# A change to a kernel

A Trainium2 kernel in Tile. Each change is traced through the code before it is run; then its result is given, and at the end why.

## The inputs

From the reference program:

~~~python
D_MODEL = 1024
BATCH = 1
SEQ = 256
DEPTH = 2
N_MIXERS = 2
N_MLA_LAYERS = (DEPTH + 1) // 2
N_DIL_LAYERS = DEPTH // 2
MLA_HEADS = 16
MLA_NOPE = 64
MLA_ROPE = 32
MLA_QK = MLA_NOPE + MLA_ROPE
MLA_V = 64
Q_LORA = 3 * D_MODEL // 8
KV_LORA = D_MODEL // 4
MLA_IN = Q_LORA + KV_LORA + MLA_ROPE
ROPE_THETA = 10000.0
Q_BLOCK = 128
DIL_GROUPS = ((128, 1), (512, 4), (2048, 16))
N_DIL_GROUPS = len(DIL_GROUPS)
DIL_HEADS = 16
DIL_HEAD_DIM = 64
DIL_IN = N_DIL_GROUPS * 3 * DIL_HEADS * DIL_HEAD_DIM
N_BUCKETS = 32
MAX_DISTANCE = 1024
D_FF = 4 * D_MODEL
N_MOD = 6
EPS = 1e-6
DEPTH_2 = 1
CHUNK = 64
MIX_WIDTH = D_MODEL
LRU_WIDTH = MIX_WIDTH // 2
LRU_BLOCKS = 8
LRU_BLOCK = LRU_WIDTH // LRU_BLOCKS
CONV_WIDTH = 4
LRU_C = 8.0
ATT_WIDTH = MIX_WIDTH - LRU_WIDTH
ATT_HEADS = 8
ATT_HEAD_DIM = ATT_WIDTH // ATT_HEADS
LEFT_CHUNKS = 8
BAND_CHUNKS = LEFT_CHUNKS + 1
REL_CLIP = 128
MEM_LEN = 256
MEM_HEADS = 4
MEM_HEAD_DIM = D_MODEL // MEM_HEADS
PEER_HEADS = 8
N_KEYS = 128
def setup_inputs(seed=0):
    out = dict(first_inputs(seed))
    for name, value in second_inputs(seed + 1).items():
        if name != "x":
            out[name + "_2"] = value
    return out
def setup_inputs(seed=0):
    import zlib
    import numpy as np
    out = dict(_drawn_inputs(seed))
    spreads = {}
    factors = {'norm_mix': 4.784,
     'mla_g_qa': 8.0,
     'mla_g_kva': 3.97,
     'mla_g_q': 8.0,
     'mla_g_k': 8.0,
     'dil_g_q': 8.0,
     'dil_g_k': 8.0,
     'rel_bias': 2.779,
     'conv_b_2': 2.688,
     'gate_a_b_2': 8.0,
     'gate_x_b_2': 8.0,
     'norm_grp_a_2': 3.547,
     'norm_grp_b_2': 3.643,
     'norm_cross_2': 8.0,
     'norm_mem_2': 8.0,
     'norm_ffn_2': 23.756,
     'norm_final_2': 7.937}
    for name, (base, spread) in spreads.items():
        noise = np.random.default_rng([zlib.crc32(name.encode()), seed]).standard_normal(out[name].shape)
        drawn = base * np.exp(spread * noise) if base else spread * noise
        out[name] = jnp.asarray(drawn.astype(out[name].dtype))
    for name, factor in factors.items():
        out[name] = (out[name] * factor).astype(out[name].dtype)
    return out
~~~

## The kernel

This version passes the check below. Parts that the changes do not touch are left out, as marked.

~~~python
import itertools
import math
from contextlib import ExitStack, nullcontext
import numpy as np
import concourse.bass as bass
import concourse.tile as tile
from concourse import mybir
from concourse._compat import with_exitstack
F32 = mybir.dt.float32
F32R = mybir.dt.float32r
BF = mybir.dt.bfloat16
F16 = mybir.dt.float16
# ... lines 13 to 17 left out
T = 256
D = 1024
# ... lines 20 to 35 left out
def _consts():
# ... lines 37 to 40 left out
    c["b64"] = b
# ... lines 42 to 84 left out
def layout(inp):
# ... lines 86 to 92 left out
    cols, off, n = {}, {}, 0
    for l in range(2):
        cols[f"ada_b{l}"] = _col(i["ada_b"][l])
        cols[f"norm_mix{l}"] = _col(i["norm_mix"][l])
        cols[f"norm_mlp{l}"] = _col(i["norm_mlp"][l])
    cols["g_qa"] = _col(i["mla_g_qa"][0])
    cols["g_kva"] = _col(i["mla_g_kva"][0])
    for s in "qk":
        g = i[f"mla_g_{s}"][0]
        cols[f"g_{s}n"] = np.tile(g[:64], 2)[:, None]
        cols[f"g_{s}r"] = np.tile(g[64:], 4)[:, None]
        cols[f"dg_{s}"] = np.tile(i[f"dil_g_{s}"][0], (1, 2)).T
    cols["norm_mix2"] = _col(i["norm_mix_2"][0])
    cols["conv_w"] = i["conv_w_2"][0].reshape(4, 4, 128).transpose(2, 0, 1).reshape(128, 16)
    for s in ("conv_b", "gate_a_b", "gate_x_b", "lru_lambda", "norm_grp_a", "norm_grp_b",
              "norm_cross", "norm_mem", "norm_ffn"):
        cols[s] = _col(i[s + "_2"][0])
    arr = list(cols.values())
    o["cols"] = np.concatenate(arr, axis=1)
# ... lines 112 to 176 left out
def _coloff():
    widths = [("ada_b0", 48), ("norm_mix0", 8), ("norm_mlp0", 8), ("ada_b1", 48), ("norm_mix1", 8),
              ("norm_mlp1", 8), ("g_qa", 3), ("g_kva", 2), ("g_qn", 1), ("g_qr", 1), ("dg_q", 3),
              ("g_kn", 1), ("g_kr", 1), ("dg_k", 3), ("norm_mix2", 8), ("conv_w", 16), ("conv_b", 4),
# ... lines 181 to 190 left out
def program(ctx: ExitStack, tc, I, out, co, stop=None):
# ... lines 192 to 201 left out
    tmp = pre.enter_context(pool("tmp"))
    K = cst.tile([128, CONST.shape[1]], F32, name="const")
    C = cst.tile([128, I["cols"].shape[1]], F32, name="cols")
    K2 = pk.tile([128, CONST2.shape[1]], F32, name="const2")
    ONES = {}
# ... lines 207 to 210 left out
    k2 = lambda n: ONES[n] if n in ONES else K2[:, COFF2[n][0]:COFF2[n][0] + COFF2[n][1]]
    cc = lambda n, j=0, w=1: C[:, co[n][0] + j:co[n][0] + j + w]
# ... lines 213 to 244 left out
    def lin(ps, w, X, m, kcs=1, p=None, aside=iter(())):
        if p is None:
            p = ps.tile([128, X[0].shape[2]], F32, name="acc")
        for c in range(kcs):
            H, L = slab(w[m * kcs + c])
            next(aside, None)
            for k in range(8):
                s = slice(128 * k, 128 * k + 128)
                kk = 8 * c + k
                mm3(p, (H[:, s], L[:, s]), (X[0][:, kk], X[1][:, kk]), kk == 0, kk == 8 * kcs - 1)
        return p
    def lin_tok(ps, w, X, emit, perm=None, kts=8, ns=2):
# ... lines 257 to 272 left out
    def rsqrt(r, p, tp=None, kept=lambda i: i):
        n, w = p.shape
        tp = tp or tmp
        h = tp.tile([128, w], F32, name="rs_h", bufs=2)[:n]
        t = tp.tile([128, w], F32, name="rs_t", bufs=2)[:n]
        nc.scalar.activation(h, p, AF.Ln, bias=kc("eps")[:n])
        nc.scalar.activation(h, h, AF.Exp, bias=kc("lnh")[:n], scale=-0.5)
        nc.scalar.activation(t, h, AF.Square, scale=2.0)
        kept(nc.vector.scalar_tensor_tensor(t, p, EPS, t, op0=OP.add, op1=OP.mult))
        kept(nc.vector.scalar_tensor_tensor(r, t, 3.0, h, op0=OP.subtract, op1=OP.mult, reverse0=True))
        return r
# ... lines 284 to 291 left out
    def rstd_of(ps, sqs, ones, n=None, r=None):
# ... lines 293 to 295 left out
        return rsqrt(tmp.tile([128, T], F32, name="rstd", bufs=2) if r is None else r, p)
    def square(v):
        sq = tmp.tile([128, T], F32, name="sq", bufs=3)
        nc.scalar.activation(sq, v, AF.Square)
        return sq
    def sums(tiles, n):
        acc = tmp.tile([128, T], F32, name="ssq", bufs=2)
        nc.scalar.activation(acc, tiles(0), AF.Square)
        for k in range(1, n - 1):
            nc.gpsimd.tensor_tensor(acc, acc, square(tiles(k)), op=OP.add)
        return acc, square(tiles(n - 1))
    def pair(w=T):
        return [act.tile([128, 8, w], F32R, name="h" + s) for s in "HL"]
    def split(X, k, v, view=lambda v: v):
# ... lines 310 to 312 left out
    def normed(tiles, n, r, g, X, k0=0, shift=None):
        for k in range(n):
            h = tmp.tile([128, T], F32, name="hn", bufs=3)
            nc.vector.scalar_tensor_tensor(h, tiles(k), g(k), r, op0=OP.mult, op1=OP.mult)
            if shift is not None:
                h2 = tmp.tile([128, T], F32, name="hs", bufs=3)
                nc.scalar.activation(h2, h, AF.Identity, bias=shift(k))
                h = h2
            split(X, k0 + k, h)
        return X
    xt = lambda k: x[:, k]
    xsq = []
    def x_squares(m):
        if m == 0:
            xsq[:] = [tmp.tile([128, T], F32, name="ssq", bufs=2)]
            nc.scalar.activation(xsq[0], x[:, 0], AF.Square)
        elif m < 7:
            nc.gpsimd.tensor_tensor(xsq[0], xsq[0], square(x[:, m]), op=OP.add)
        else:
            xsq.append(square(x[:, 7]))
# ... lines 333 to 336 left out
    def shifts(l, half, X, k=0, n=8):
        c = 24 * half + k
        v = MOD[l][:, c:c + n, None].to_broadcast([128, n, 2])
        split([p[:, k:k + n, T:].rearrange("p a b -> p () a b") for p in X], 0, v)
    def residual(ps, w, X, gate=None, kcs=1, aside=iter(()), nxt=None):
        for m in range(8):
            p = lin(ps, w, X, m, kcs, aside=aside)
# ... lines 344 to 348 left out
            if nxt is not None:
                gained(nxt[0], m, nxt[1](m))
    def x_rstd(pn, cols=True, r=None):
        r = rstd_of(pn, xsq, k2("o1024"), r=r)
        return (r, columns(pn, r)) if cols else r
    def columns(pn, r):
        rc = tmp.tile([128, 2], F32, name="rc", bufs=2)
# ... lines 356 to 364 left out
    def evict(o, p):
        alt[0] += 1
        if alt[0] % 2:
            nc.scalar.activation(o, p, AF.Copy)
        else:
            nc.vector.tensor_copy(o, p)
    cond = ada_pool.tile([128, 1024], F32, name="cond")
    MOD = [pk.tile([128, 48], F32, name=f"mod{l}") for l in range(2)]
    GA = [pk.tile([128, 16], F32, name=f"ga{l}") for l in range(2)]
    def silu_c(mp, ps):
# ... lines 375 to 383 left out
        for n in range(2):
# ... lines 385 to 387 left out
            evict(cond[:, 512 * n:512 * n + 512], p.rearrange("p a b -> p (a b)"))
    def ada_tile(l, j, pool_too=False, tp=None, bufs=2, behind=False):
        raw = (tp or ada_pool).tile([128, 1024], F32, name="araw", bufs=bufs)
        (late if behind else dma)(raw, I["adaT"][l, j])
        if pool_too:
            nc.gpsimd.tensor_tensor(raw, raw, cond, op=OP.mult)
            nc.scalar.activation(raw, raw, AF.Copy, accum_out=MOD[l][:, j:j + 1])
            return
        nc.vector.tensor_tensor_reduce(raw, raw, cond, scale=1.0, scalar=0.0, op0=OP.mult, op1=OP.add,
                                       accum_out=MOD[l][:, j:j + 1])
    def ada_end(l, part):
        s = slice(8 * part, 8 * part + 8)
        nc.vector.tensor_add(MOD[l][:, s], MOD[l][:, s], cc(f"ada_b{l}", 8 * part, 8))
        if part % 3 == 1:
            n = ("norm_mix", "norm_mlp")[part // 3]
            o = slice(8 * (part // 3), 8 * (part // 3) + 8)
            nc.vector.scalar_tensor_tensor(GA[l][:, o], MOD[l][:, s], 1.0, cc(f"{n}{l}", 0, 8),
                                           op0=OP.add, op1=OP.mult)
    def ada_part(l, parts, pool_of=2, *where):
        for part in parts:
            for j in range(8 * part, 8 * part + 8):
                ada_tile(l, j, j % pool_of == 0, *where)
            ada_end(l, part)
    def ada_steps(l, parts, pool_of=2):
        for part in parts:
            for j in range(8 * part, 8 * part + 8):
                ada_tile(l, j, j % pool_of == 0, behind=True)
                if j % 8 == 7:
                    ada_end(l, part)
                yield
    def mod_normed(l, half):
        with pool("psn", space=PS) as pn:
            r = rstd_of(pn, xsq, k2("o1024"))
        return normed(xt, 8, r, lambda k: GA[l][:, 8 * half + k:8 * half + k + 1], pair(),
                      shift=lambda k: MOD[l][:, 24 * half + k:24 * half + k + 1])
    def gate_col(l, half):
        return lambda m: MOD[l][:, 24 * half + 16 + m:24 * half + 17 + m]
    def shifted(l, half):
        X = pair(T + 2)
        shifts(l, half, X)
        return X, lambda k: GA[l][:, 8 * half + k:8 * half + k + 1]
    def joined(o, p, r, f):
        t = tmp.tile([128, T], F32, name="hn", bufs=3)
        c = tmp.tile([128, 1], F32, name="sh", bufs=4)
        nc.vector.tensor_mul(t, p[:, :T], r)
        nc.scalar.activation(c, p[:, T:T + 1], AF.Copy)
        nc.scalar.activation(o, t, f, bias=c)
        return o
    def mlp(l, X, aside=iter(()), g=None):
        with pool("mlp") as mp, pool("psm", 4, space=PS) as ps:
            hid = [mp.tile([128, 32, T], F32R, name="hid" + s, bufs=1) for s in "HL"]
            def up(m, p):
                v = joined(tmp.tile([128, T], F32, name="hs", bufs=3), p, r, AF.Relu)
                nc.gpsimd.tensor_tensor(v, v, v, op=OP.mult)
                split(hid, m, v)
            pend = []
            for m in range(32):
                pend.append((m, lin(ps, I[f"w1_{l}"], X, m)))
                if m == 0:
                    r = x_rstd(ps, cols=False)
                if m > 0:
# ... lines 449 to 455 stand in the diff
        PT = ps.tile([128, 2, T], F32, name=tag, bufs=bufs)
        pt = mp.tile([128, 2, T], F32, name="pt", bufs=2)
        for b, t in blocks:
            nc.tensor.transpose(PT[:, b, 128 * t:128 * t + 128], P[:, t, 128 * b:128 * b + 128], ident)
        if (1, 0) in blocks:
            nc.scalar.activation(pt, PT, AF.Copy)
        else:
            nc.scalar.activation(pt[:, 0], PT[:, 0], AF.Copy)
            nc.scalar.activation(pt[:, 1, 128:], PT[:, 1, 128:], AF.Copy)
        return pt
    def add_max(o, a, b, mx):
        nc.vector.tensor_tensor_reduce(o, a, b, scale=1.0, scalar=-3.0e38, op0=OP.add, op1=OP.max, accum_out=mx)
    def merged(a, b):
        for x in a:
            yield
            next(b, None)
            yield
        yield from b
    opair = {}
    def attend(ps, mp, P, h, vcols, done, tag="PT", bufs=2):
        pt = transposed(ps, mp, P, tag=tag, bufs=bufs)
        i = h % 2
        if i == 0:
            opair[0] = ps.tile([128, T], F32, name="o", bufs=1)
        o = opair[0]
        for b in range(2):
            nc.tensor.matmul(o[64 * i:64 * i + 64], vcols(b), pt[:, b], start=b == 0, stop=b == 1)
        if i == 1:
            done(h // 2, o)
    def softmax(P, S, scale=None, cols=None):
        mx = tmp.tile([128, 2], F32, name="mx", bufs=4)
        ng = tmp.tile([128, 2], F32, name="ng", bufs=4)
        su = tmp.tile([128, 2], F32, name="sums", bufs=4)
        nc.vector.reduce_max(mx, S, axis=AX.X)
        if cols is None:
            nc.vector.tensor_scalar(ng, mx, -scale, None, op0=OP.mult)
        else:
            nc.vector.tensor_mul(ng, mx, cols[1])
        for b in range(2):
            nc.scalar.activation(P[:, b], S[:, b], AF.Exp, bias=ng[:, b:b + 1],
                                 scale=scale if cols is None else cols[0][:, b:b + 1],
                                 accum_out=su[:, b:b + 1])
        nc.vector.reciprocal(su, su)
        for b in range(2):
            nc.vector.tensor_scalar(P[:, b], P[:, b], su[:, b:b + 1], None, op0=OP.mult)
    def halves(v, w, p=None):
        n = v.shape[0]
        H, L = (p.tile([n, w], F32R, name="r8" + s, bufs=2) if p else tmp.tile([128, w], F32R, name="hn" if s == "H" else "hs", bufs=3)[:n]
# ... lines 504 to 511 left out
    def rope_tables(start):
# ... lines 513 to 518 left out
        for nm, quarter in (("sin", 0.0), ("cos", 0.25)):
            kf = tmp.tile([128, T], F32, name="hn", bufs=3)
# ... lines 521 to 538 left out
    def mla(sin, cos, X, r):
        with pool("mla") as mp:
# ... lines 541 to 543 left out
            with pool("mlap") as lp, pool("psacc", 5, space=PS) as pa, pool("psss", space=PS) as ps:
                def rope(o, a, b):
                    t1 = tmp.tile([128, T], F32, name="hn", bufs=3)
                    t2 = tmp.tile([128, T], F32, name="hs", bufs=3)
# ... lines 548 to 555 left out
                def aside(n):
# ... lines 557 to 564 left out
                for m in (3, 4, 0, 1, 2):
                    aside(PL[0])
                    joined(lat[:, m], lin(pa, w, X, m), r, AF.Identity)
                    if m == 4:
                        rl = rstd_of(pa, [square(lat[:, 3]), square(lat[:, 4])], k2("o256"))
                        normed(lambda k: lat[:, 3 + k], 2, rl, lambda k: cc("g_kva", k), XK)
                pr = [joined(lp.tile([128, T], F32, name="rotn", bufs=4), lin(pa, w, X, m), r, AF.Identity) for m in (5, 6)]
                rope(kr, *pr)
                rl = rstd_of(pa, [square(lat[:, k]) for k in range(3)], k2("o384"))
                normed(lambda k: lat[:, k], 3, rl, lambda k: cc("g_qa", k), XQ)
                have = {}
                def tile_of(w, X, kts, m):
                    p = pa.tile([128, T], F32, name="acc")
# ... lines 578 to 584 left out
                def head_rstd(ss):
                    return halves(rsqrt(tmp.tile([128, T], F32, name="rstd", bufs=2)[:8], ss), T, lp)
                def norm_heads(o, raw, rop, r8, g, half):
                    t = [lp.tile([128, T], F32, name="rotn", bufs=4) for _ in range(2)]
                    h = 8 * half
                    for j in range(2):
                        b = pa.tile([128, T], F32, name="acc")
                        spread(b, 8 + j, r8)
                        nc.vector.scalar_tensor_tensor(t[j], rop[(2 * half + j) % len(rop)], cc(f"g_{g}r"), b,
# ... lines 594 to 596 left out
                    for m in range(4):
                        b = pa.tile([128, T], F32, name="acc")
                        spread(b, m, r8)
                        v = raw[:, 4 * half + m]
                        nc.vector.scalar_tensor_tensor(v, v, cc(f"g_{g}n"), b, op0=OP.mult, op1=OP.mult)
# ... lines 602 to 614 left out
                for m in range(8):
# ... lines 616 to 619 left out
                    sums_of(kss[-1], k2("indn")[:, 16 * (m % 4):16 * (m % 4) + 8], square(p), m % 4 == 0, False)
                    if m % 4 == 3:
                        sums_of(kss[-1], k2("one")[:32, :8], ksq[:32], False, True)
# ... lines 623 to 627 left out
                def project_q(j):
                    if j % 2 == 0:
                        qss.append(ps.tile([8, T], F32, name="ss", bufs=2))
                    for i in range(2):
# ... lines 632 to 634 left out
                        sums_of(qss[-1], k2("indn")[:, 16 * (m % 4):16 * (m % 4) + 8], square(p), m % 4 == 0, False)
                    pr = tile_of(I["w_qb"], XQ, 3, 4 * j + 2)
                    rope(rot[:, j], pr, tile_of(I["w_qb"], XQ, 3, 4 * j + 3))
                    sums_of(qss[-1], k2("indr")[:, 16 * (j % 2):16 * (j % 2) + 8], square(rot[:, j]), False, j % 2 == 1)
                def project_v(n):
                    lin_tok(pa, I["w_kvv"][n:n + 1], XK, lambda t, _, p: evict(V[:, t, 512 * n:512 * n + 512], p), kts=2, ns=1)
# ... lines 641 to 643 left out
                aside(PL[1])
                norm_heads(KK, kraw, [kr], kr8[0], "k", 0)
                project_q(1)
                aside(PL[2])
# ... lines 648 to 652 left out
                aside(PL[3])
                norm_heads(Q, qraw, rots, qr8[0], "q", 0)
                aside(PL[4])
# ... lines 656 to 662 left out
                for h in range(16 + 2):
                    if h < 16:
                        S = pa.tile([128, 2, T], F32, name="acc")
# ... lines 666 to 670 left out
                    aside(PL[5])
                    if h > 1:
                        i = h - 2
                        pt = transposed(pa, lp, Ps.pop(i), tag="acc", bufs=5)
# ... lines 675 to 682 left out
                nxt = shifted(0, 1)
                residual(pa, I["w_mla_o"], O, gate_col(0, 0), nxt=nxt)
        return nxt[0]
# ... lines 686 to 688 left out
    def t5():
        with pool("t5", side="right") as mp, pool("pst5", space=PS, side="right") as ps:
# ... lines 691 to 702 left out
            tH = mp.tile([128, 192], F32R, name="tH")
            tL = mp.tile([128, 192], F32R, name="tL")
            nc.scalar.activation(tH, tf, AF.Copy)
            nc.vector.tensor_sub(tL, tf, tH)
            bd = [dram.tile([128, w], BF, name=f"buck_d{g}") for g, w in enumerate(WB)]
            for s, (c0, w) in enumerate(((0, 192), (192, 192), (384, 128), (512, 128))):
                pk = mp.tile([128, 192], I32, name="pk")[:, :w]
                late(pk, I["posk"][:, c0:c0 + w])
                fk = []
                for j, p in enumerate(parts):
                    f = half(pk, *p, "k")
                    fk.append(mp.tile([128, 192], F32, name=f"d{j}")[:, :w])
                    nc.vector.tensor_scalar(fk[j], f, fq[j][:, s:s + 1], None, op0=OP.subtract)
                rel, b = fk
                nc.vector.scalar_tensor_tensor(rel, rel, 65536.0, b, op0=OP.mult, op1=OP.add)
                nc.vector.tensor_scalar(b, rel, 0.0, -16.0, op0=OP.is_le, op1=OP.mult)
                nc.vector.scalar_tensor_tensor(rel, rel, -1.0, rel, op0=OP.mult, op1=OP.max)
                for th in TH:
                    nc.vector.scalar_tensor_tensor(b, rel, float(th), b, op0=OP.is_ge, op1=OP.add)
                if s < 2:
                    win = mp.tile([128, 192], F32, name="win")
                    late(win, I["window"][:, c0:c0 + w])
                    nc.vector.tensor_mul(b, b, win)
                bb = mp.tile([128, 192], BF, name="bb")[:, :w]
                nc.vector.tensor_scalar(bb, b, 16.0, None, op0=OP.add)
                g = s // 2
                dma(bd[g][:, w * (s % 2):w * (s % 2) + w], bb)
                yield
            for g, w in enumerate(WB):
                M = 4 * NH[g]
                CH = 1024
                for c in range(0, 32 * w, CH):
                    br = mp.tile([128, CH], BF, name="br", bufs=2)
                    dma(br, bass.AP(tensor=bd[g].tensor, offset=bd[g].offset + c, ap=[[32 * w, 4], [0, 32], [1, CH]]))
                    oh = mp.tile([128, CH], F32R, name="oh", bufs=1)
                    nc.vector.tensor_scalar(oh, br, kc("bid"), None, op0=OP.is_equal)
                    ob = mp.tile([128, CH], F32, name="ob", bufs=2)[:M]
                    tc0 = 64 * g
                    for n in range(0, CH, 512):
                        p = ps.tile([128, 512], F32, name="t5acc", bufs=2)[:M]
                        nc.tensor.matmul(p, tH[:, tc0:tc0 + M], oh[:, n:n + 512], start=True, stop=False)
                        nc.tensor.matmul(p, tL[:, tc0:tc0 + M], oh[:, n:n + 512], start=False, stop=True)
                        evict(ob[:, n:n + 512], p)
# ... lines 746 to 754 stand in the diff
            og = {}
            ST = mp.tile([128, 3, 2, 2, 16], F32, name="ST")
            S0 = mp.tile([128, 2, 2, 16], F32, name="S0")
            st_ = lambda g: ST[:, g] if g else S0
            at = lambda u: (u % 3, u // 3)
            Pz = [mp.tile([128, 2, T], F32, name=f"Pz{i}") for i in range(5)]
            for p in Pz:
                nc.gpsimd.memset(p[:, 0, 192:], 0.0)
                nc.gpsimd.memset(p[:, 1, :64], 0.0)
            def by(g):
                def pm(v, t=None):
                    v = v.rearrange("p (t i) -> p t i" if g == 0 else "p (i t) -> p t i", t=2)
                    return v if t is None else v[:, t]
                return pm
            Vs, qk = {}, {}
            def project(u, s):
                g, j = at(u)
                if j % 4 == 0 and s == "q":
# ... lines 773 to 786 stand in the diff
                pm = by(g)
                w = 192 if g == 0 else 128
                q, k = qk.pop((u, "q")), qk.pop((u, "k"))
                for h in (2 * j, 2 * j + 1):
                    if h % 2 == 0:
                        bsrc = bias_d[min(g, 1)][16 * max(g - 1, 0):16 * max(g - 1, 0) + 16]
                        B = mp.tile([128, 2, 2, w], F32, name="B" if g else "B0", bufs=4 if g else 2)
                        for t in range(2):
                            dma(B[:, t], bsrc[h:h + 2].rearrange("h q (t k) -> q t h k", t=2)[:, t])
                            if g:
                                nc.gpsimd.tensor_tensor(B[:, t], B[:, t], k2(f"m{g}")[:, None, :].to_broadcast([128, 2, 128]),
                                                        op=OP.add)
                    bh = B[:, :, h % 2]
                    rows = slice(64 * (h % 2), 64 * (h % 2) + 64)
                    S = ps.tile([128, 2, w], F32, name="S", bufs=3)
                    for t in range(2):
                        kt = k[rows, 64 * t:64 * t + 192] if g == 0 else pm(k[rows], t)
                        nc.tensor.matmul(S[:, t], pm(q[rows], t), kt, start=True, stop=True)
                    sb = mp.tile([128, 2, 192], F32, name="sb", bufs=2)[:, :, :w]
                    for t in range(2):
                        add_max(sb[:, t], S[:, t], bh[:, t], st_(g)[:, t, 0, h:h + 1])
                    ng = tmp.tile([128, 2], F32, name="ng", bufs=4)
                    nc.vector.tensor_scalar(ng, st_(g)[:, :, 0, h], -1.0, None, op0=OP.mult)
                    P = Pz[(2 * u + h % 2) % 5]
                    for t in range(2):
                        o = P[:, t, 64 * t:64 * t + 192] if g == 0 else P[:, t, 64:192]
                        nc.scalar.activation(o, sb[:, t], AF.Exp, bias=ng[:, t:t + 1], accum_out=st_(g)[:, t, 1, h:h + 1])
            def values(u):
                g, j = at(u)
                pm = by(g)
                for h in (2 * j, 2 * j + 1):
                    vc = lambda b: Vs[g, h // 8][:, b, 64 * (h % 8):64 * (h % 8) + 64]
                    def done(j, o):
                        og[g, j] = mp.tile([128, T], F32, name=f"og{g}", bufs=5)
                        if g == 0:
                            evict(og[g, j].rearrange("p (t i) -> p i t", t=2), o.rearrange("p (i t) -> p i t", t=2))
                        else:
                            evict(og[g, j], o)
                    (attend if g == 0 else attend_diag)(ps, mp, Pz[(2 * u + h % 2) % 5], h, vc, done, "S", 3)
            wt = {}
            def weights(j):
                hs = slice(2 * j - 2, 2 * j + 2)
                p = ps.tile([128, 2, 2, 4], F32, name="S", bufs=3)
                for t in range(2):
                    for half in range(2):
                        nc.tensor.matmul(p[64 * half:64 * half + 64, t], k2("by2")[:, 64 * t:64 * t + 64], S0[:, half, :, hs],
# ... lines 833 to 852 left out
            def combine(j):
                w = wt.pop(j)
                for g in range(3):
                    b = pa.tile([128, T], F32, name="acc")
# ... lines 857 to 865 left out
            for u in range(24 + 3):
                next(aside, None)
                if u < 24:
                    for s in "qk":
# ... lines 870 to 874 left out
                if u == 24:
                    fill = memv(0, mp, pa, 1)
# ... lines 877 to 894 left out
            for _ in aside:
                pass
            nxt = shifted(1, 1)
            residual(pa, I["w_dil_o"], O, gate_col(1, 0), nxt=nxt)
        return nxt[0]
    def attend_diag(ps, mp, P, h, vcols, done, tag, bufs):
# ... lines 901 to 904 left out
        evict(pt, PT)
# ... lines 906 to 914 left out
    def mix2(X):
        with pool("mix2") as mp, pool("ps2", space=PS) as ps, pool("psacc", 4, space=PS) as pa:
# ... lines 917 to 922 left out
            lam = cc("lru_lambda", 0, 4)
# ... lines 924 to 941 left out
            nc.vector.tensor_scalar(nb[:, :4], cc("gate_a_b", 0, 4), -1.0, None, op0=OP.mult)
            nc.vector.tensor_scalar(nb[:, 4:], cc("gate_x_b", 0, 4), -1.0, None, op0=OP.mult)
# ... lines 944 to 947 left out
            rstd = []
            def value_proj():
                lin_tok(pa, I["w_v2"], X, lambda t, n, p: nc.scalar.activation(V[:, t], p, AF.Copy, scale=rstd[1][:, t:t + 1]), ns=1)
# ... lines 951 to 960 left out
            def conv(t):
                cw = lambda j: cc("conv_w", 4 * j + t)
                nc.vector.tensor_scalar(xc[:, t], xr[:, t, :T], cw(0), cc("conv_b", t), op0=OP.mult, op1=OP.add)
                for j in range(1, 4):
                    nc.vector.scalar_tensor_tensor(xc[:, t], xr[:, t, j:j + T], cw(j), xc[:, t], op0=OP.mult, op1=OP.add)
            def lru_gate(a):
                for t in range(4):
                    p = pa.tile([128, T], F32, name="acc")
# ... lines 969 to 995 left out
            qk, Ps = {}, {}
            def project(j):
                q, k = (mp.tile([128, T], F32, name=n, bufs=3) for n in ("q2", "k2"))
                nc.vector.tensor_mul(q, lin(pa, I["w_in2"], X, 8 + j), rstd[0])
                nc.vector.tensor_mul(k, lin(pa, I["w_in2"], X, 12 + j), r8)
                qk[j] = q, k
            def scores(j):
                q, k = qk.pop(j)
                for h in (2 * j, 2 * j + 1):
# ... lines 1005 to 1008 left out
                    mx = tmp.tile([128, 2], F32, name="mx", bufs=4)
                    ng = tmp.tile([128, 2], F32, name="ng", bufs=4)
                    su = tmp.tile([128, 2], F32, name="sums", bufs=4)
# ... lines 1012 to 1031 left out
            def group(v, g, k0):
                r = rstd_of(pa, [square(v[:, k]) for k in range(4)], k2("o512"))
                normed(lambda k: v[:, k], 4, r, lambda k: cc(g, k), Y, k0)
            r8 = mp.tile([128, T], F32, name="r8")
            ps_ = [lin(pa, I["w_in2"], X, m) for m in range(1)]
            rstd.append(x_rstd(pa, cols=False))
            ps_ += [lin(pa, I["w_in2"], X, m) for m in range(1, 3)]
            for m in range(4):
                p = ps_[m] if m < 3 else lin(pa, I["w_in2"], X, m)
                nc.vector.tensor_mul(xr[:, m, 3:], p, rstd[0])
                conv(m)
            rstd.append(columns(pa, rstd[0]))
            nc.vector.tensor_scalar(r8, rstd[0], 0.125, None, op0=OP.mult)
            Y = [mp.tile([128, 8, T], F32R, name="y2" + s) for s in "HL"]
            def gate_in(m):
                nc.vector.tensor_mul(gl[:, m], lin(pa, I["w_in2"], X, 4 + m), rstd[0])
            fill = []
            for step in ORDER:
                f = dict(g=gate_in, a=lru_gate, v=lambda _: value_proj(), l=lambda _: lru(), e=lambda _: lru_end(),
                         c=lambda _: lru_scan(), G=lambda _: group(ya, "norm_grp_a", 0), p=project, s=scores, o=values,
                         F=lambda _: fill.append(memv(1, mp, pa, 1)), f=lambda _: next(fill[0]))[step[0]]
                f(int(step[1:] or 0))
            group(yb, "norm_grp_b", 4)
            nxt = pair(), lambda k: cc("norm_cross", k)
            residual(pa, I["w_out2"], Y, nxt=nxt)
        return nxt[0]
# ... lines 1058 to 1061 left out
    def memk(start, between):
# ... lines 1063 to 1070 left out
        for k in range(8):
            g = cc("norm_mem", k)
            nc.scalar.activation(MN[0][:, k], mem[:, k], AF.Copy, scale=g)
            nc.vector.scalar_tensor_tensor(MN[1][:, k], mem[:, k], g, MN[0][:, k], op0=OP.mult, op1=OP.subtract)
            nc.tensor.matmul(p, k2("o1024"), square(mem[:, k]), start=k == 0, stop=k == 7)
        rsqrt(rm["row"], p)
        for m in range(8):
            p = lin(mem_ps, I["w_km"], MN, m)
# ... lines 1079 to 1087 left out
    def memv(n, mp, ps, bufs=2):
        pp = [ps.tile([128, 512], F32, name="acc") for _ in range(2)]
        for c in range(4):
            raw = mp.tile([128, 2, T], F32, name="mraw", bufs=bufs)
            dma(raw, I["memT"][:, 2 * c:2 * c + 2])
            X = [mp.tile([128, 2, T], F32R, name="m" + s, bufs=bufs) for s in "HL"]
            for j in range(2):
                g = cc("norm_mem", 2 * c + j)
# ... lines 1096 to 1108 left out
    def cross(X, nxt):
        with pool("cross") as mp, pool("psc", space=PS) as ps, pool("psacc", 4, space=PS) as pa:
# ... lines 1111 to 1116 left out
            def project(h):
                qs[h] = mp.tile([128, 2, T], F32, name="qm", bufs=2)
                for d in range(2):
                    evict(qs[h][:, d], lin(pa, I["w_qm"], X, 2 * h + d))
            def scores(h):
                if not sc:
                    rc = x_rstd(pa)[1]
                    for v in (1 / 16, -1 / 16):
                        sc.append(mp.tile([128, 2], F32, name=f"sc{len(sc)}"))
                        nc.vector.tensor_scalar(sc[-1], rc, v, None, op0=OP.mult)
                S = ps.tile([128, 2, T], F32, name="S", bufs=3)
                q = qs.pop(h)
                for t in range(2):
                    for d in range(2):
                        nc.tensor.matmul(S[:, t], q[:, d, 128 * t:128 * t + 128], km[:, 2 * h + d],
                                         start=d == 0, stop=d == 1)
                Ps[h] = mp.tile([128, 2, T], F32, name="P", bufs=3)
                softmax(Ps[h], S, cols=sc)
            def values(h):
                pt = transposed(ps, mp, Ps.pop(h), tag="S", bufs=3)
                for d in range(2):
                    j = 2 * h + d
                    o = ps.tile([128, T], F32, name="o", bufs=1)
                    for b in range(2):
                        nc.tensor.matmul(o, vm[:, b, 128 * j:128 * j + 128], pt[:, b], start=b == 0, stop=b == 1)
                    split(O, j, o)
            for h in range(6):
                if h < 4:
                    project(h)
                if 0 < h < 5:
                    scores(h - 1)
                if h > 1:
                    values(h - 2)
            residual(pa, I["w_om"], O, nxt=(nxt, lambda k: cc("norm_ffn", k)))
    def top16(v, val, idx, scr):
        nc.vector.max(val[:, :8], v)
        nc.vector.max_index(idx[:, :8], val[:, :8], v)
        nc.vector.match_replace(scr, val[:, :8], v, -3.0e38)
        nc.vector.max(val[:, 8:], scr)
        nc.vector.max_index(idx[:, 8:], val[:, 8:], scr)
    GH, TC = 32, 16
    LAST = 2
    AHEAD, STASH = 36, 84
    WID = [16 // (i + 1) for i in range(8)]
    OFF = [sum(WID[:i]) for i in range(9)]
    NC = OFF[8] + 8
    def peer(Xq, done):
        xtok = xpool.tile([128, 2, D], F32, name="xtok")
        r = xpool.tile([128, T], F32, name="rq")
        with pool("psn", 2, space=PS, side="right") as pn:
            x_rstd(pn, False, r)
            for t in range(2):
                for k in range(0, 8, 4):
# ... lines 1170 to 1176 stand in the diff
            iT = [mp.tile([128, T], F16 if j < 2 else F32, name=f"iT{j}") for j in range(3)]
            gp = [mp.tile([128, T], F16, name=f"gp{j}") for j in range(2)]
            iota = mp.tile([128, 128, TC], F16, name="iota")
            io = mp.tile([128, 128], F32, name="io")
            dma(io, I["iota"])
            nc.vector.tensor_copy(iota, io[:, :, None].to_broadcast([128, 128, TC]))
            spill = dram.tile([STASH - AHEAD, 128, T], F32, name="spill")
            ga = {}
            def up(n2):
                H, L = slab(I["uT"][n2])
                p = ps.tile([128, T], F32, name="acc")
                for k in range(8):
                    s = slice(128 * k, 128 * k + 128)
                    mm3(p, (H[:, s], L[:, s]), (X[0][:, k], X[1][:, k]), k == 0, k == 7)
                if AHEAD <= n2 < STASH:
                    a = mp.tile([128, T], F32, name="gs", bufs=2)
                else:
                    a = ga[n2] = mp.tile([128, T], F32, name="ga", bufs=AHEAD)
                nc.scalar.activation(a, p, AF.Gelu_apprx_tanh)
                if AHEAD <= n2 < STASH:
                    dma(spill[n2 - AHEAD], a)
            todo = iter(range(STASH))
            debt = [0.0]
            def fill(us):
                debt[0] += us
                while debt[0] > 0:
                    debt[0] -= 1.5
                    n2 = next(todo, None)
                    if n2 is not None:
                        up(n2)
            with pool("route") as rp, pool("psr", space=PS) as pr:
                sk = rp.tile([128, 16, 128], F32, name="sk")
                dma(sk, I["skT"].rearrange("p (a n) -> p a n", a=16))
                val = [rp.tile([128, 8, 2, 16], F32, name=f"val{t}") for t in range(2)]
                idx = [rp.tile([128, 8, 2, 16], U32, name=f"idx{t}") for t in range(2)]
                tops = [rp.tile([128, 8, 16], F32, name=f"tops{t}") for t in range(2)]
                posi = [rp.tile([128, 8, 16], U32, name=f"posi{t}") for t in range(2)]
                got = [[rp.tile([128, 128], F32, name=f"got{t}{j}") for j in range(3)] for t in range(2)]
                R = 4
                def candidates(t, h0):
                    c = rp.tile([128, R, NC], F32, name="cand", bufs=2)
                    v = val[t][:, h0:h0 + R]
                    for i in range(8):
                        nc.vector.tensor_tensor(c[:, :, OFF[i]:OFF[i + 1]], v[:, :, 0, i:i + 1].to_broadcast([128, R, WID[i]]),
# ... lines 1221 to 1227 left out
                def chosen(t, h0):
                    hs, n = slice(h0, h0 + R), 16 * R
                    cols = slice(16 * h0, 16 * h0 + n)
# ... lines 1231 to 1244 left out
                    for half, rk in enumerate((ra, rb)):
# ... lines 1246 to 1250 left out
                        nc.vector.reduce_sum(got[t][half][:, cols], eq, axis=AX.X)
# ... lines 1252 to 1270 left out
                for m in range(17):
                    if m < 16:
                        qs[m] = rp.tile([128, T], F32, name="q", bufs=2)
                        nc.scalar.activation(qs[m], lin(ps, I["w_query"], Xq, m), AF.Copy)
# ... lines 1275 to 1298 left out
            with pool("psv", space=PS) as pv:
                acc = [[pv.tile([128, 512], F32, name=f"v{t}{n}") for n in range(2)] for t in range(2)]
                with pool("gates") as gt:
# ... lines 1302 to 1333 left out
                    for n2 in range(128):
# ... lines 1335 to 1355 left out
                        nxt = n2 + AHEAD
                        if nxt < STASH:
                            ga[nxt] = mp.tile([128, T], F32, name="ga", bufs=AHEAD)
                            dma(ga[nxt], spill[nxt - AHEAD])
                        elif nxt < 128:
                            up(nxt)
                tables(LOGEXP)
                with pool("fin") as gt:
# ... lines 1364 to 1370 left out
                    def add(t, n):
                        xs = xtok[:, t, cs[n]]
# ... lines 1373 to 1375 left out
                    def gain(t):
                        kept(nc.vector.tensor_mul(ys[t][:, cs[0]], xtok[:, t, cs[0]], nf[:, cs[0]]))
                    def total(t):
                        kept(nc.vector.tensor_add(rs[t], ss[t][:, 0:1], ss[t][:, 1:2]))
                    def put(t, n):
                        kept(nc.vector.scalar_tensor_tensor(ys[t][:, cs[n]], xtok[:, t, cs[n]], rs[t], nf[:, cs[n]],
                                                            op0=OP.mult, op1=OP.mult))
                        dma(out[0, 128 * t:128 * t + 128, cs[n]], ys[t][:, cs[n]])
                    add(0, 0)
                    add(0, 1)
                    add(1, 0)
                    total(0)
                    gain(1)
                    add(1, 1)
                    rsqrt(rs[0], rs[0], gt, kept)
                    total(1)
                    put(0, 0)
                    put(0, 1)
                    rsqrt(rs[1], rs[1], gt, kept)
                    nc.scalar.activation(ys[1][:, cs[0]], ys[1][:, cs[0]], AF.Copy, scale=rs[1])
                    dma(out[0, 128:, cs[0]], ys[1][:, cs[0]])
                    put(1, 1)
    try:
        tables(LOGEXP)
        mem_stack = ExitStack()
        mem_pool = mem_stack.enter_context(pool("mem", side="right"))
        mem_ps = mem_stack.enter_context(pool("psmem", 4, space=PS, side="right"))
        with pool("start") as start:
            X = pair(T + 2)
            n = iter(range(8))
            def between():
                k = next(n)
                for j in (k, 8 + k):
                    ada_tile(0, j, j < 8, start, 8)
                    nc.vector.tensor_add(MOD[0][:, j:j + 1], MOD[0][:, j:j + 1], cc("ada_b0", j))
                nc.vector.scalar_tensor_tensor(GA[0][:, k:k + 1], MOD[0][:, 8 + k:9 + k], 1.0, cc("norm_mix0", k),
                                               op0=OP.add, op1=OP.mult)
            silu_c(start, mem_ps)
            dma(C, I["cols"])
            memk(start, between)
            dma(K2, I["const2"])
            dma(x, I["xT"])
            r = rstd_of(mem_ps, (square(x[:, k]) for k in range(8)), k2("o1024"), 8)
            for k in range(8):
                gained(X, k, GA[0][:, k:k + 1])
            shifts(0, 0, X)
            sin, cos = rope_tables(start)
            tables(LOGEXP)
            for j in range(3):
                kb = start.tile([128, 1024], F32, name="araw", bufs=8)[:16, :512]
                dma(kb, I["bconst"][:, 512 * j:512 * j + 512])
                nc.vector.tensor_copy(KB[:, 512 * j:512 * j + 512], kb)
# ... lines 1428 to 1438 stand in the diff
        check("mix2")
        xpool = ctx.enter_context(pool("xtok", side="right"))
        xq_stack = ExitStack()
        xq_pool = xq_stack.enter_context(pool("xq", side="right"))
        Xq = [xq_pool.tile([128, 8, T], F32R, name="xq" + s) for s in "HL"]
        cross(X, Xq)
        check("cross")
        peer(Xq, xq_stack.close)
    except Stop:
        pass
    if stop is not None:
        if stop == "cross": xq_stack.close()
        for t in range(2):
            with pool(f"fin{t}", space=PS) as ps:
                o = act.tile([128, 8, T], F32, name="hH").rearrange("p a b -> p (a b)")[:, :1024]
                for k in range(8):
                    p = ps.tile([128, 128], F32, name="p", bufs=2)
                    nc.tensor.transpose(p, x[:, k, 128 * t:128 * t + 128], ident)
                    nc.vector.tensor_copy(o[:, 128 * k:128 * k + 128], p)
                dma(out[0, 128 * t:128 * t + 128], o)
        ada.close()
        pre.close()
_OUT = (1, T, D)
def kernel(**inputs):
    import concourse.bacc as bacc
    from concourse.bass_utils import run_bass_kernel_spmd
    arrays, co = layout({k: np.asarray(v) for k, v in inputs.items()})
    nc = bacc.Bacc("TRN2", target_bir_lowering=False, num_devices=1)
    I = {k: nc.dram_tensor("in_" + k, a.shape, mybir.dt.from_np(a.dtype), kind="ExternalInput").ap()
         for k, a in arrays.items()}
    out = nc.dram_tensor("out_x", _OUT, F32, kind="ExternalOutput").ap()
    with tile.TileContext(nc, schedule_with_timeline_sim=True) as tc:
        program(tc, I, out, co)
    r = run_bass_kernel_spmd(nc, [{"in_" + k: a for k, a in arrays.items()}], core_ids=[0])
    return r.results[0]["out_x"]
~~~

## The check

Each version is built for the chip and then run in the instruction-level simulator with its race detector on. The run must end, and the outputs must be finite and agree with the reference within bounds. A version can fail by a data race, a semaphore race, a deadlock, NaN or inf, wrong values, a read of memory that it has not written, or a refusal by the build. The simulator fills memory that was never written with NaN and refuses most reads of bytes that still belong to an earlier tile. Tile gives a tile its slot at its first write; tiles of one tag take their slots in the order in which the code first writes them, while other ready work may be reordered; a deadlock over slots is found when the kernel is built. The race detector takes semaphore waits and drains, with what follows from them, as order. Queue order serves between TensorE's matmuls and transposes, except in the row-tile case below; on another engine it does not order a compute instruction's write after an earlier compute instruction's read, whatever the distance. It also counts as data races, when nothing orders them, two engines on one PSUM bank and 32-partition quadrant, reads included; two matmuls from different row tiles of one tiling mode into one bank and quadrant; and two Pool instructions in which different Q7 cores both read or both write the same 16 partitions, the cores being counted from each operand's start partition. A wait on an engine's compute instruction covers its earlier compute instructions. Most reads of SBUF or PSUM bytes last written under another tensor's name are refused, padding included.

## Change 1, to the kernel above

~~~diff
--- before.py
+++ after.py
@@ -449,7 +449,7 @@
                     up(*pend.pop(0))
                 next(aside, None)
             up(*pend.pop(0))
-            nxt = g and (pair(), g)
+            nxt = g and g()
             residual(ps, I[f"w2_{l}"], hid, gate_col(l, 1), 4, aside, nxt)
         return nxt and nxt[0]
     def transposed(ps, mp, P, blocks=((0, 0), (0, 1), (1, 0), (1, 1)), tag="PT", bufs=2):
@@ -746,9 +746,13 @@
                     o = bias_d[g]
                     dma(bass.AP(tensor=o.tensor, offset=o.offset + c, ap=[[32 * w, 4], [128 * w, NH[g]], [1, CH]]), ob)
                     yield
-    def dil(aside):
-        X = mod_normed(1, 0)
+    def dil(XS, aside):
         with pool("dil") as mp, pool("psd", space=PS) as ps, pool("psacc", 4, space=PS) as pa:
+            shifts(1, 0, XS)
+            first = lin(pa, I["w_dq0"], XS, 0)
+            r = x_rstd(pa, cols=False)
+            qk0 = joined(mp.tile([128, T], F32, name="q0"), first, r, AF.Identity)
+            X = normed(xt, 8, r, lambda k: GA[1][:, k:k + 1], [v[:, :, :T] for v in XS], shift=lambda k: MOD[1][:, k:k + 1])
             gq = mp.tile([128, 3], F32, name="gq")
             nc.vector.tensor_scalar(gq, cc("dg_q", 0, 3), 0.125, None, op0=OP.mult)
             O = [mp.tile([128, 8, T], F32R, name="do" + s) for s in "HL"]
@@ -773,14 +777,16 @@
                     v = Vs[g, j // 4] = mp.tile([128, 2, 512], F32, name="dv", bufs=4)
                     lin_tok(pa, I[f"w_dv{g}"][j:j + 4], X, lambda t, n, p: evict(v[:, t], p), perm=by(g), ns=1)
                 p = pa.tile([128, 2, T], F32, name="acc")
+                if u == 0 and s == "q":
+                    return qk0, p[:, 1]
                 lin(pa, I[f"w_d{s}{g}"], X, j, p=p[:, 0])
-                return p
+                return p[:, 0], p[:, 1]
             def norm_qk(u, s, p):
-                nc.tensor.matmul(p[:, 1], k2("b64"), square(p[:, 0]), start=True, stop=True)
-                r = rsqrt(tmp.tile([128, T], F32, name="rstd", bufs=2), p[:, 1])
+                nc.tensor.matmul(p[1], k2("b64"), square(p[0]), start=True, stop=True)
+                r = rsqrt(tmp.tile([128, T], F32, name="rstd", bufs=2), p[1])
                 qk[u, s] = mp.tile([128, T], F32, name="d" + s, bufs=3)
                 g = u % 3
-                nc.vector.scalar_tensor_tensor(qk[u, s], p[:, 0], gq[:, g:g + 1] if s == "q" else cc("dg_k", g), r,
+                nc.vector.scalar_tensor_tensor(qk[u, s], p[0], gq[:, g:g + 1] if s == "q" else cc("dg_k", g), r,
                                                op0=OP.mult, op1=OP.mult)
             def scores(u):
                 g, j = at(u)
@@ -1170,7 +1176,7 @@
                     p = pn.tile([128, 512], F32, name="tr")
                     for j in range(4):
                         nc.tensor.transpose(p[:, 128 * j:128 * j + 128], x[:, k + j, 128 * t:128 * t + 128], ident)
-                    nc.vector.tensor_copy(xtok[:, t, 128 * k:128 * k + 512], p)
+                    evict(xtok[:, t, 128 * k:128 * k + 512], p)
         X = normed(xt, 8, r, lambda k: cc("norm_ffn", k), pair())
         pre.close()
         with pool("peer") as mp, pool("psp", 2, space=PS) as ps:
@@ -1428,11 +1434,11 @@
         mem_stack.close()
         X = mla(sin, cos, X, r)
         check("mix0")
-        mlp(0, X, itertools.chain(ada_steps(0, [5]), merged(t5(), ada_steps(1, range(2)))))
+        X = mlp(0, X, itertools.chain(ada_steps(0, [5]), merged(t5(), ada_steps(1, [1, 0]))), lambda: (pair(T + 2), lambda k: GA[1][:, k:k + 1]))
         check("mlp0")
-        X = dil(ada_steps(1, (2, 3, 4)))
+        X = dil(X, ada_steps(1, (2, 3, 4)))
         check("mix1")
-        X = mlp(1, X, ada_steps(1, [5]), g=lambda k: cc("norm_mix2", k))
+        X = mlp(1, X, ada_steps(1, [5]), g=lambda: (pair(), lambda k: cc("norm_mix2", k)))
         ada.close()
         check("mlp1")
         X = mix2(X)
~~~

### Trace

1. Hunks in order.
 - `mlp`: `g` becomes a callable that returns the pair and the gain. Tags `hH`/`hL` in `act`.
 - `dil` head: takes `XS` of width 258, projects query tile 0 from unnormalised data, then normalises in place. New tag `q0`; `acc` banks of `psacc`; tag `rstd`.
 - `project`/`norm_qk`: pass a tuple of two operands instead of one PSUM tile.
 - `peer`: four PSUM copies go through `evict` to `xtok`.
 - Calls: layer 0's mlp now returns a pair, and layer 1's ada parts run as `[1, 0]`.

2. Is `GA[1][:, 0:8]` written in program order before `gained(nxt[0], m, nxt[1](m))` reads it? In `mlp`, `next(aside, None)` stands in the 32-trip loop, so there are 32 calls there. Calls 1 to 8 serve `ada_steps(0, [5])`. Call 9 enters `merged`. That generator yields once after an item of `t5()` and once after `next(b, None)`, so calls 9 to 32 give 12 steps of each. The eighth step of b falls at call 24. There j = 15, so `if j % 8 == 7` runs `ada_end(1, 1)`. With part 1, `part % 3 == 1` holds and `o = slice(0, 8)`, so GA's first eight columns are written. The old order would have needed 16 b steps, not reached by call 32. The reordering is what makes this work.

3. Is `MOD[1][:, 0:8]` ready for `shifts(1, 0, XS)`? Part 0 takes b steps 9 to 16, and step 16 is overall call 40. `residual(..., 4, aside, nxt)` makes four calls per m through `lin`, 32 more, so call 40 falls in m = 1. `shifts` comes after `mlp` returns, with c = 0. Written in time.

4. Does the aside still end? From the printed yields, `t5` gives 4, then 32*w/1024 per group. With `bd[g]` covering two slices, w is 384 and 256, giving 12 + 8. So 24 items take 48 merged calls, and 8 + 48 + 1 = 57 fits in 64. Lines 691 to 702 are not shown, but the order of the two parts does not alter the count.

5. Slots of `hH`/`hL`. In mlp(0), X is a live pair during the 32 up projections. The new pair is first written by `gained` at m = 0 of the residual, after the last `up(*pend.pop(0))`. X has no reader after that, so even a single slot per tag gives no cycle. The width 258 already occurs through `shifted`, so the slot does not grow. In `dil`, `XS` is reused in place, and the next pair comes from `shifted(1, 1)` after all projections.

6. Shape and content of `first`. `lin` with `p=None` makes `[128, 258]`, that is 1032 bytes, inside one 2 KiB bank. Columns 0 to 255 hold W(x·GA); columns 256 and 257 hold W·shift. Both parts of XS exist first: `gained` ran for m 0 to 7, and `shifts` writes `T:`. `joined` forms `p[:, :T] * r` and adds `p[:, T:T+1]` as bias, which equals W(x·GA·r + shift). That is the projection the old code formed from `mod_normed(1, 0)`. `I["w_dq0"]` with m = 0, kcs = 1 takes slab 0, the same one u = 0 (g 0, j 0) took.

7. Where does `r` come from? `x_rstd(pa, cols=False)` sums `xsq`, which the removed `mod_normed` also consumed at this point. Between the residual and this read nothing printed makes another `sq` or `ssq` tile; `shifts` and `lin` make none. r sits in `rstd` with two slots; its last reader is the eighth trip of `normed`, before any `norm_qk` in program order. No slot cycle.

8. PSUM space for `rstd_of` in `pa`: its tile name is in lines left out. `cross` calls `x_rstd(pa)` beside S 3, o 1 and four `acc` banks, already eight banks, so the tile must share `acc`. In `dil`, S 3 + o 1 + acc 4 is likewise eight. `first` and the sum take two of the four `acc` slots and are freed by `joined` and `rsqrt`.

9. In-place normalisation. `normed(..., [v[:, :, :T] for v in XS])` overwrites bytes that `first`'s 24 or so matmuls read. The writes are ACT or Vector, the readers TensorE, through the same tile, so Tile's access history makes a wait for the write after read. The data come from `xt` = x, not XS, so nothing is scaled twice. `normed` indexes `k0 + k`, so all eight blocks are renewed before `lin_tok` or later `lin`. `lin` is called with `p=p[:, 0]`, so the view's width is not used for a shape; its slice per kk is 256 wide, matching.

10. `project(0, "q")` returns `qk0, p[:, 1]` after the value projection. p's first half is never written; is it read? `norm_qk` uses `p[0]` = `qk0` in SBUF for `square` and for the final product, and `p[1]` for the matmul with `start=True` and `rsqrt`. No read touches the unwritten half. The product has SBUF inputs starting at partition 0. For other (u, s), the tuple equals the old halves. Lines 870 to 874 between `project` and `norm_qk` are not shown; whether they index the value cannot be settled from print.

11. Bytes of `q0`: 1 KiB per partition in `dil`. The total cannot be formed from the printed lines, and the growth is small.

12. `peer`: `evict` sends copies to ACT and Vector in turn. Both can read PSUM fp32, as the Trainium skill's PSUM page states, and each `tr` tile has one reader in its own bank. The two engines write disjoint ranges of `xtok`, in one tile tracked by Tile. Four evictions leave `alt[0]`'s parity as it was. `Copy` needs no special table set, since the skill's ScalarE page lists copy in every set.

13. mlp(1): `lambda: (pair(), ...)` returns the same pair and gain as before, and `nxt[0]` goes to `mix2`.

14. Weighing. The riskiest access is the read of `GA[1]` by the residual, closed by `ada_steps(1, [1, 0])` reaching j = 15 at call 24 of 32. The next is the in-place rewrite of XS, closed by Tile's tracking. What remains is unseen space and unseen loop lines. The forecast is a pass.

Verdict before the run: it passes the check (chance of passing: 84 in 100).

### Result

The version passed the check.

## Why change 1 passed

A near version read memory that it had not written, or went out of bounds:

~~~text
RuntimeError: Attempt to read data for sbuf tensor ga1_92 (id: 19) accessed memory that's uninitialized
~~~

From that version to this one:

~~~diff
--- before.py
+++ after.py
@@ -749,4 +749,5 @@
     def dil(XS, aside):
         with pool("dil") as mp, pool("psd", space=PS) as ps, pool("psacc", 4, space=PS) as pa:
+            shifts(1, 0, XS)
             first = lin(pa, I["w_dq0"], XS, 0)
             r = x_rstd(pa, cols=False)
@@ -1434,5 +1435,5 @@
         X = mla(sin, cos, X, r)
         check("mix0")
-        X = mlp(0, X, itertools.chain(ada_steps(0, [5]), merged(t5(), ada_steps(1, range(2)))), lambda: shifted(1, 0))
+        X = mlp(0, X, itertools.chain(ada_steps(0, [5]), merged(t5(), ada_steps(1, [1, 0]))), lambda: (pair(T + 2), lambda k: GA[1][:, k:k + 1]))
         check("mlp0")
         X = dil(X, ada_steps(1, (2, 3, 4)))
~~~

The weakest place is the order between the aside work and the residual of layer 0's `mlp`. `gained(nxt[0], m, nxt[1](m))` reads a column of `GA[1]`, which only `ada_end(1, 1)` writes, at the last step of part 1.

`mlp` calls `next(aside, None)` 32 times, then `residual` adds four calls per m. Calls 1 to 8 serve `ada_steps(0, [5])`; after that `merged` gives step n of `ada_steps(1, ...)` at call 8 + 2n. With `[1, 0]`, part 1 ends at step 8, call 24. The first `gained` comes after call 36, so the write is traced first.

With `range(2)`, part 1 ended at step 16, call 40, inside m = 1. At m = 0 the read of `GA[1]` was therefore traced before any write, and Tile had no earlier writer to wait for. The message names `ga1_92` as uninitialized, which fits.

The swap makes part 0 late: `MOD[1][:, 0:8]` is complete only at call 40. `shifted(1, 0)` would run `shifts` after call 32, too early, so `shifts(1, 0, XS)` moved to the head of `dil`. The rule, that a read takes its data from writers already emitted, follows from the code and the message.

The trace in hindsight. The forecast was right. Step 2 decided it: `ada_end(1, 1)` at call 24, ahead of the first `gained`, and the old order too late. Step 3 closed the companion risk, part 0 at call 40 before `shifts`. Recounted: 32 + 8 × 4 = 64 calls, 24 items of `t5` from the printed yields, 48 merged calls, 1032 bytes for 258 columns, eight banks. Steps 4, 8, 10 and 11 leaned on left-out lines: the start of `t5`, the tile in `rstd_of`, the loop around `project`, and the space total. The pass settles these doubts for the check, on the simulator; the chip is not run.

To carry over. When a consumer is moved into a loop that also advances a generator of producer steps, count the generator's calls up to the first read and check that the producing step, part order included, has been emitted by then.
